# A change to a kernel

A Trainium2 kernel in Tile. Each change is traced through the code before it is run; then its result is given, and at the end why.

## The inputs

From the reference program:

~~~python
D_MODEL = 1024
BATCH = 1
SEQ = 256
DEPTH = 2
MEM_LEN = 256
D_RG = 1024
RG_BLOCKS = 4
RG_BLOCK = D_RG // RG_BLOCKS
RG_C = 8.0
CONV_W = 4
D_ML = 1024
ML_HEADS = 4
ML_HEAD_DIM = D_ML // ML_HEADS
ML_CHUNK = 128
D_XA = 1024
XA_HEADS = 4
XA_HEAD_DIM = D_XA // XA_HEADS
N_BRANCH = 3
N_IN = 2 * D_RG + 2 * D_ML + 2 * ML_HEADS + D_XA + N_BRANCH * D_MODEL
D_FF = 3584
N_EXPERTS = 8
TOP_K = 2
MOE_BLOCK = 128
N_DENSE = (DEPTH + 1) // 2
N_MOE = DEPTH // 2
EPS = 1e-6
DEPTH_2 = 1
GRID_W = 64
DILATED_GROUPS = ((128, 1), (512, 4), (2048, 16))
N_GROUPS_A = len(DILATED_GROUPS)
HEADS_PER_GROUP_A = 8
HEAD_DIM_A = 64
N_HEADS_A = N_GROUPS_A * HEADS_PER_GROUP_A
GROUP_WIDTH_A = HEADS_PER_GROUP_A * HEAD_DIM_A
A_QKV_WIDTH = 3 * N_HEADS_A * HEAD_DIM_A
BAND_BLK = 64
N_HEADS_B = 8
N_KV_B = 2
GQA_GROUP_B = N_HEADS_B // N_KV_B
HEAD_DIM_B = 128
B_Q_WIDTH = N_HEADS_B * HEAD_DIM_B
B_KV_WIDTH = N_KV_B * HEAD_DIM_B
ROPE_THETA = 10000.0
Q_BLOCK = 128
N_BRANCHES = 2
def setup_inputs(seed=0):
    out = dict(first_inputs(seed))
    for name, value in second_inputs(seed + 1).items():
        if name != "x":
            out[name + "_2"] = value
    return out
def setup_inputs(seed=0):
    import zlib
    import numpy as np
    out = dict(_drawn_inputs(seed))
    spreads = {}
    factors = {'rg_b_a': 8.0,
     'rg_b_x': 4.617,
     'ml_b_i': 64.0,
     'mem_norm_g': 7.066,
     'mix_norm_2': 6.999,
     'b_gate_2': 8.0,
     'q_norm_2': 8.0,
     'k_norm_2': 8.0,
     'ffn2_norm_2': 2.901}
    for name, (base, spread) in spreads.items():
        noise = np.random.default_rng([zlib.crc32(name.encode()), seed]).standard_normal(out[name].shape)
        drawn = base * np.exp(spread * noise) if base else spread * noise
        out[name] = jnp.asarray(drawn.astype(out[name].dtype))
    for name, factor in factors.items():
        out[name] = (out[name] * factor).astype(out[name].dtype)
    return out
~~~

## The kernel

This version passes the check below. Parts that the changes do not touch are left out, as marked.

~~~python
import math
from contextlib import ExitStack
import numpy as np
import concourse.bass as bass
import concourse.tile as tile
from concourse import mybir
F32 = mybir.dt.float32
F32R = mybir.dt.float32r
I32 = mybir.dt.int32
U32 = mybir.dt.uint32
AF = mybir.ActivationFunctionType
OP = mybir.AluOpType
AX = mybir.AxisListType
P = 128
# ... lines 15 to 25 left out
RAW_BUFS = 4
SPLIT_BUFS = 3
LOOK = 2
def _ws(w, cols=256):
    k, n = w.shape
# ... lines 31 to 33 left out
def _ws_down(w):
    k, n = w.shape
# ... lines 36 to 62 left out
    at, n = {}, 0
# ... lines 64 to 68 left out
        at[name] = n
# ... lines 70 to 74 left out
    at, n = {}, 0
    for name, w in CST:
        at[name] = (n, w)
        n += w
    return at, n
def _constants():
    at, n = _cst_index()
    c = np.zeros((P, n), np.float32)
    def put(name, a):
        o, w = at[name]
        c[:a.shape[0], o:o + w] = a
# ... lines 86 to 114 left out
    at, n = _prm_index()
# ... lines 116 to 149 left out
    a["f0w2"] = _ws_down(f["ffn_w2"][0])
    for nm in ("w1", "w3"):
        w = f["moe_" + nm][0]
        a["m" + nm] = np.ascontiguousarray(
            w.reshape(8, 2, 4, P, FFB, 512).transpose(0, 4, 1, 3, 2, 5)).reshape(8 * FFB * 2, P, 2048)
    w = f["moe_w2"][0]
    a["mw2"] = np.ascontiguousarray(
        w.reshape(8, FFB, 4, P, 2, 512).transpose(0, 1, 4, 3, 2, 5)).reshape(8 * FFB * 2, P, 2048)
    for i in (1, 2):
        a[f"f{i}w1"], a[f"f{i}w3"] = _ws(f[f"ffn{i}_w1_2"][0]), _ws(f[f"ffn{i}_w3_2"][0])
        a[f"f{i}w2"] = _ws_down(f[f"ffn{i}_w2_2"][0])
    w = f["w_in_2"][0]
    pa = w[:, :4608].reshape(D, 3, 3, 4, 2, 64)
    qk = pa[:, :2].transpose(0, 3, 2, 1, 4, 5).reshape(D, 3072)
    pv = pa[:, 2].reshape(D, 3, 2, 256).transpose(0, 2, 1, 3).reshape(D, 1536)
    gq = w[:, 4608:5632].reshape(D, 8, P)[:, :, rp].reshape(D, 1024)
    gk = w[:, 5632:5888].reshape(D, 2, P)[:, :, rp].reshape(D, 256)
    a["win2"] = _ws(np.concatenate([qk, pv, gq, gk, w[:, 5888:]], 1))
    a["wa2"] = _ws(f["w_branch_a_2"][0])
    a["wb2"] = _ws(f["w_branch_b_2"][0])
    a["wo2"] = _ws(f["w_out_2"][0])
    perm = _perm()
    tab = np.concatenate([f["rel_bias_2"], np.full((1, 24), NEG, np.float32)], 0)
    ti = perm.reshape(2, P)
    bias = np.zeros((8, P, 2, 512), np.float32)
    for g, dil in enumerate((1, 4, 16)):
        for qt in range(2):
            q = ti[qt][:, None]
            k = (perm if g == 0 else ti[qt])[None, :]
            rel = k - q
            ok = (rel % dil == 0) & (np.abs(rel) <= 64 * dil)
            idx = np.where(ok, _buckets(np.where(ok, rel // dil, 0) * dil), 32)
            o, n = ((0, 256), (256, 128), (384, 128))[g]
            bias[:, :, qt, o:o + n] = tab[idx][:, :, g * 8:g * 8 + 8].transpose(2, 0, 1)
    a["bias2"] = bias.reshape(8, P, 1024)
    return a
class Step:
    def __init__(self, chunks, fn, hold=False):
        self.chunks = chunks
        self.fn = fn
        self.hold = hold
class Kernel:
    def __init__(self, tc, A, out, ctx):
        self.tc, self.nc, self.A, self.out = tc, tc.nc, A, out
        self.cst = ctx.enter_context(tc.tile_pool(name="cst", bufs=1))
        self.stream = ctx.enter_context(tc.tile_pool(name="stream", bufs=1))
        self.act = ctx.enter_context(tc.tile_pool(name="act", bufs=1))
        self.ps = ctx.enter_context(tc.tile_pool(name="ps", bufs=1, space=bass.MemoryType.PSUM))
        self.uid = 0
    def name(self, s):
        self.uid += 1
        return f"{s}_{self.uid}"
    def psum(self):
        return self.ps.tile([P, 512], F32, name=self.name("ps"), tag="ps", bufs=8)
    def t2k(self, dt=F32):
        return self.act.tile([P, 512], dt, name=self.name("a"), tag="a", bufs=self.n_act)
    def t1k(self, dt=F32):
        return self.act.tile([P, 256], dt, name=self.name("b"), tag="b", bufs=6)
    def small(self, n, dt=F32):
        return self.act.tile([P, n], dt, name=self.name("s"), tag=f"s{n}", bufs=16 if n <= 4 else 8 if n <= 16 else 3)
    def run(self, steps, small=False):
        nc = self.nc
        flat = [c for s in steps for c in s.chunks]
# ... lines 213 to 238 stand in the diff
                holds.append(n)
            n += len(s.chunks)
        used = 0
        for s in steps:
            if s.hold:
                holds.pop(0)
            need = used + len(s.chunks)
            look = min(len(flat), need + LOOK - 1, *holds[:1]) if s.chunks else 0
            load()
            while ns < look:
                do_split()
                ns += 1
                load()
            got = split[used:need]
            for i in range(used, need):
                split[i] = None
            used = need
            s.fn(*got)
    def mm3(self, out, lh, ll, rh, rl, first, last):
        mm = self.nc.tensor.matmul
        mm(out, lh, rh, start=first, stop=False)
        mm(out, lh, rl, start=False, stop=False)
        mm(out, ll, rh, start=False, stop=last)
    def tt(self, out, a, b, op=OP.mult):
        self.nc.vector.tensor_tensor(out=out, in0=a, in1=b, op=op)
    def stt(self, out, a, s, b, op0, op1):
        self.nc.vector.scalar_tensor_tensor(out, a, s, b, op0=op0, op1=op1)
    def ts(self, out, a, s1, s2=None, op0=OP.mult, op1=None):
        if op1 is None:
            self.nc.vector.tensor_scalar(out, a, s1, None, op0=op0)
        else:
            self.nc.vector.tensor_scalar(out, a, s1, s2, op0=op0, op1=op1)
    def actf(self, out, a, f, scale=1.0, bias=0.0, **kw):
        self.nc.scalar.activation(out, a, f, bias=bias, scale=scale, **kw)
    def split(self, src, hi, lo, scale=None):
        if scale is None:
            self.nc.scalar.copy(hi, src)
            self.tt(lo, src, hi.bitcast(F32), OP.subtract)
        else:
            self.actf(hi, src, AF.Identity, scale=scale)
            self.stt(lo, src, scale, hi.bitcast(F32), OP.mult, OP.subtract)
    def split_pair(self, src, hi, lo, scales):
        halves = [slice(m * T, (m + 1) * T) for m in range(2)]
        for s, c in zip(halves, scales):
            self.actf(hi[:, s], src[:, s], AF.Identity, scale=c)
        for s, c in zip(halves, scales):
            self.stt(lo[:, s], src[:, s], c, hi.bitcast(F32)[:, s], OP.mult, OP.subtract)
    def split2k(self, src, scale=None):
        hi, lo = self.t2k(F32R), self.t2k(F32R)
        self.split(src, hi, lo, scale)
        return hi, lo
    def rsqrt(self, src, n, scale):
        w = self.small(6 * n)
        v, vh, y, a = (w[:, i * n:(i + 1) * n] for i in range(4))
        ti = self.small(n, I32)
        self.ts(v, src, scale, EPS, OP.mult, OP.add)
        self.ts(ti, v.bitcast(I32), 1, None, OP.logical_shift_right)
        self.ts(vh, v, -0.5)
        self.ts(ti, ti, -1.0, float(0x5F3759DF), OP.mult, OP.add)
        cur = ti.bitcast(F32)
        for _ in range(3):
            self.tt(a, cur, cur)
            self.tt(a, a, vh)
            self.stt(y, a, 1.5, cur, OP.add, OP.mult)
            cur = y
        return y
    def rows(self, col):
        dg = self.t1k()
        for t in range(2):
            self.ts(dg[:, t * P:(t + 1) * P], self.ident, col[:, t:t + 1])
        p = self.psum()
        for t in range(2):
            self.nc.tensor.matmul(p[:, t * P:(t + 1) * P], self.ones, dg[:, t * P:(t + 1) * P],
                                  start=True, stop=True)
        return p[:, :T]
    def sumsq(self, m, src, acc):
        if m == 0:
            self.actf(acc, src, AF.Square)
        else:
            s = self.t1k()
            self.actf(s, src, AF.Square)
            self.tt(acc, acc, s, OP.add)
    def cols(self, acc, p, o=0):
        for t in range(2):
            self.nc.tensor.matmul(p[:, o + t:o + t + 1], acc[:, t * P:(t + 1) * P], self.ones[:, 0:1],
                                  start=True, stop=True)
    def rstd_cols(self, acc):
        p = self.psum()
        self.cols(acc, p)
        return self.rsqrt(p[:, :2], 2, 1.0 / D)
    def rstd_rows(self, acc):
        p = self.rows(self.rstd_cols(acc))
        r = self.t1k()
        self.nc.scalar.copy(r, p)
        return r
    def zmm(self, w, x, nk=DK, cols=256, koff=0, first=True, last=True, p=None, mo=0):
        hi, lo = w
        p = p or self.psum()
        nm = cols // P
        for k in range(nk):
            for m in range(nm):
                o = k * cols + m * P
                kk = koff + k
                self.mm3(p[:, (mo + m) * T:(mo + m + 1) * T], hi[:, o:o + P], lo[:, o:o + P],
                         self.fx(x[0], kk), self.fx(x[1], kk),
                         first and k == 0 and m == 0, last and k == nk - 1 and m == nm - 1)
        return p
    @staticmethod
    def fx(tiles, k):
        return tiles[k // 2][:, (k % 2) * T:(k % 2 + 1) * T]
    def zmm_tok(self, w, x):
        hi, lo = w
        p = self.psum()
        for t in range(2):
            for k in range(DK):
                xh = self.fx(x[0], k)[:, t * P:(t + 1) * P]
                xl = self.fx(x[1], k)[:, t * P:(t + 1) * P]
                self.mm3(p[:, t * T:(t + 1) * T], xh, xl, hi[:, k * T:(k + 1) * T], lo[:, k * T:(k + 1) * T],
                         k == 0, k == DK - 1)
        return p
    def prm(self, name, l=None, i=0, n=1, half=False):
        at = self.prm_at[name if l is None else (name, l)]
        return (self.prmh_t if half else self.prm_t)[:, at + i:at + i + n]
    def c(self, name):
        o, w = self.cst_at[name]
# ... lines 364 to 370 stand in the diff
        self.memt = [self.t2k() for _ in range(4)]
        for j in range(4):
            nc.sync.dma_start(self.memt[j].rearrange("p (k t) -> p k t", k=2), A["mem"][:, 2 * j:2 * j + 2, :])
        nc.scalar.dma_start(self.X, A["x"])
        self.Xt = [self.X[:, 2 * j:2 * j + 2, :] for j in range(4)]
        self.prm_t = self.cst.tile([P, npr], F32, name="prm")
        nc.gpsimd.dma_start(self.prm_t, A["prm"])
        self.cst_t = self.cst.tile([P, ncs], F32, name="cstt")
        nc.gpsimd.dma_start(self.cst_t, A["cst"])
        self.bif = self.cst.tile([P, 16], F32, name="bif")
        nc.gpsimd.dma_start(self.bif, A["bif"])
        self.rb = self.cst.tile([P, 8], F32, name="rb")
        nc.gpsimd.dma_start(self.rb, A["rb"])
        self.rw = self.cst.tile([P, DK, 8], F32, name="rw")
        nc.gpsimd.dma_start(self.rw, A["rw"])
        self.ident = self.c("ident")
        self.ones = self.cst.tile([P, P], F32, name="ones")
        nc.vector.memset(self.ones, 1.0)
        self.onesr = self.cst.tile([P, P], F32R, name="onesr")
        nc.scalar.copy(self.onesr, self.ones)
        self.ones4 = self.cst.tile([4, T], F32, name="ones4")
        nc.vector.memset(self.ones4, 1.0)
        self.prmh_t = self.cst.tile([P, npr], F32, name="prmh")
        self.ts(self.prmh_t, self.prm_t, 0.5)
        self.pad = self.cst.tile([P, 2, T], F32R, name="pad")
        z = self.t2k()
        nc.vector.memset(z, 0.0)
        nc.scalar.copy(z[:, 0:P], self.ident)
        nc.scalar.copy(z[:, T + P:], self.ident)
        nc.scalar.copy(self.pad, z.rearrange("p (a t) -> p a t", a=2))
        self.softplus()
    def log1p_exp_neg(self, e, out, tmp):
        s, s2 = tmp
        self.ts(s, e, 2.0, None, OP.add)
        self.nc.vector.reciprocal(s, s)
        self.tt(s, s, e)
        self.tt(s2, s, s)
        self.ts(out, s2, 1.0 / 17, 1.0 / 15, OP.mult, OP.add)
        for c in (13, 11, 9, 7, 5, 3, 1):
            self.tt(out, out, s2)
            self.ts(out, out, 1.0 / c, None, OP.add)
        self.stt(out, out, 2.0, s, OP.mult, OP.mult)
    def softplus(self):
        lam = self.prm("rg_lambda", 0, 0, 16)
        e, a, b, o = (self.cst.tile([P, 16], F32, name=f"sp{i}") for i in range(4))
        self.actf(e, lam, AF.Abs)
        self.actf(e, e, AF.Exp, scale=-1.0)
        self.log1p_exp_neg(e, o, (a, b))
        self.ts(a, lam, -1.0, 0.0, OP.mult, OP.max)
        self.tt(o, o, a, OP.add)
        self.m2sp = self.cst.tile([P, 16], F32, name="m2sp")
        self.m4sp = self.cst.tile([P, 16], F32, name="m4sp")
        self.ts(self.m2sp, o, -2.0)
        self.ts(self.m4sp, o, -4.0)
    def norm_scaled(self, g, rs):
        hs, ls = [], []
        for j in range(4):
            t = self.t2k()
            self.tt(t.rearrange("p (k t) -> p k t", k=2), self.X_pair(j), rs[:, None, :].to_broadcast([P, 2, T]))
            hi, lo = self.t2k(F32R), self.t2k(F32R)
            self.split_pair(t, hi, lo, [g[:, 2 * j + m:2 * j + m + 1] for m in range(2)])
            hs.append(hi)
            ls.append(lo)
# ... lines 434 to 441 left out
    def softmax_t(self, p, sums, n):
        r = self.small(n)
# ... lines 444 to 448 left out
    def mixer(self, l):
        nc, A = self.nc, self.A
        S = {}
        steps = []
        def step(chunks, fn):
            return Step(chunks, fn)
        wz = lambda i, c: A[f"wz{l}"][4 * i + c]
        def mem_prep():
            g = self.prm("mem_norm_g", l, 0, 8)
            hs, ls = [], []
            for j in range(4):
# ... lines 460 to 462 left out
                hs.append(hi)
                ls.append(lo)
# ... lines 465 to 504 left out
        def gate(b, c):
            def fn(w):
                p = self.zmm(w, S["h"])
                g = self.t2k()
                for m in range(2):
                    s = slice(m * T, (m + 1) * T)
# ... lines 511 to 520 left out
        def xs(h):
            def fn():
# ... lines 523 to 530 left out
                mx, sm = self.small(2), self.small(2)
# ... lines 532 to 534 left out
                for t in range(2):
                    s = slice(t * T, (t + 1) * T)
# ... lines 537 to 602 left out
        def ifgate():
            def fn(w):
                hi, lo = w
                p = self.psum()
                for k in range(DK):
                    o = slice(k * 8, k * 8 + 8)
# ... lines 609 to 613 left out
        def ifcols():
            def fn():
# ... lines 616 to 619 left out
                z = self.small(16)
# ... lines 621 to 624 left out
                w = self.small(40)
# ... lines 626 to 633 left out
        def ifcum():
            def fn():
# ... lines 636 to 641 left out
                B, q = self.small(8), self.small(8)
# ... lines 643 to 647 left out
        def ifrows():
            def fn():
# ... lines 650 to 655 left out
                R, em = r[:4, :T], r[:4, T:]
                nc.vector.tensor_tensor_scan(R, self.ones4, p[:4, :T], 0.0, op0=OP.mult, op1=OP.max)
                self.tt(em, p[:4, T:], R, OP.add)
                self.actf(em, em, AF.Exp, scale=-1.0)
                self.ts(em, em, 3e38, None, OP.min)
                self.ts(R, R, -1.0)
                S["row"] = r
            return step([], fn)
        def ifem():
            def fn():
# ... lines 666 to 669 left out
                S["em"] = self.small(8)
                nc.vector.tensor_copy(S["em"], p[:, :8])
            return step([], fn)
        def mq(h):
            def fn(w):
# ... lines 675 to 677 left out
                for i, key in enumerate(("q", "k")):
                    p = self.psum()
                    for m in range(2):
                        for k in range(2):
                            o = (i * 2 + k) * 256 + m * P
                            s = slice(k * T, (k + 1) * T)
# ... lines 684 to 687 left out
                for t in range(2):
                    for k in range(2):
                        o = (4 + k) * 256
                        s = slice(k * T + t * P, k * T + (t + 1) * P)
# ... lines 692 to 695 left out
        def ms(h):
            def fn():
# ... lines 698 to 703 left out
                for t in range(2):
                    for d in range(2):
                        o = d * T + t * P
                        s = slice(d * T, (d + 1) * T)
# ... lines 708 to 711 left out
                for t in range(2):
                    s = slice(t * T, (t + 1) * T)
# ... lines 714 to 718 left out
        def mn(h):
            def fn():
# ... lines 721 to 727 left out
                for d in range(2):
                    for t in range(2):
                        o = t * T + d * P
                        s = slice(t * T, (t + 1) * T)
                        self.mm3(p[:, d * T:(d + 1) * T], vh[:, o:o + P], vl[:, o:o + P], wh[:, s], wl[:, s],
                                 t == 0, t == 1)
                S["den", h] = self.small(2)
# ... lines 735 to 746 left out
        def mc(h):
            def fn():
                p = self.psum()
                self.cols(S.pop(("sq", h)), p)
                r, v = S.pop(("den", h)), self.small(2)
                self.tt(v, p[:, :2], r)
                self.tt(v, v, r)
                S["rml", h] = self.small(2)
# ... lines 755 to 767 left out
        def rgw(cc):
            def fn(w):
                hi, lo = w
                for bl in range(2):
# ... lines 772 to 774 left out
                    for g, bn in enumerate(("rg_b_a", "rg_b_x")):
                        p = self.psum()
                        for m in range(2):
                            for k in range(2):
                                o = ((bl * 2 + g) * 2 + k) * 256 + m * P
                                s = slice(k * T, (k + 1) * T)
# ... lines 781 to 783 left out
                        for m in range(2):
                            s = slice(m * T, (m + 1) * T)
                            self.actf(t[:, s], p[:, s], AF.Tanh, scale=0.5,
                                      bias=self.prm(bn, l, 2 * j + m, half=True))
                        th.append(t)
                    tr, ti = th
                    E, t = self.t2k(), self.t2k()
                    for m in range(2):
                        s = slice(m * T, (m + 1) * T)
# ... lines 793 to 805 left out
        def rgscan():
            def fn():
                for j in range(4):
                    self.actf(S["t", j], S["t", j], AF.Sqrt, scale=-1.0)
                for j in range(4):
# ... lines 811 to 813 left out
                    for m in range(2):
                        s = slice(m * T, (m + 1) * T)
# ... lines 816 to 875 left out
    def ffn_post(self, g):
        S = {"h": ([], [])}
        def post(m):
            if m == 0:
                self.new_acc()
            if m % 2 == 0:
                S["h"][0].append(self.t2k(F32R))
                S["h"][1].append(self.t2k(F32R))
# ... lines 884 to 890 left out
    def ffn(self, name, nff, S, alpha, post):
# ... lines 892 to 894 left out
        seq = []
# ... lines 896 to 905 left out
        def mid():
# ... lines 907 to 916 left out
            H[0].append(hi)
            H[1].append(lo)
        nk = nff // P // 2
        def down(m, h):
# ... lines 921 to 928 left out
            return Step([A[name + "w2"][2 * m + h][:, :nk * P]], fn)
        for j in range(n):
            seq.append(Step([A[name + "w1"][j]], up1))
            if j == 0:
                seq.append(Step([], cols))
            seq.append(Step([A[name + "w3"][j]], up3))
            if j == 0:
                seq.append(Step([], rows))
            seq.append(Step([], mid))
# ... lines 938 to 940 left out
    def moe_post(self):
        S = {"xg": []}
        g = self.prm("norm_ffn_g", 1, 0, 8)
        def post(m):
            if m == 0:
                self.new_acc()
            if m % 2 == 0:
                S["xg"].append(self.t2k())
# ... lines 949 to 951 left out
    def moe_logits(self, S, c):
        def fn():
# ... lines 954 to 956 left out
            if c % 2 == 0:
                S["xT", c // 2] = [self.psum() for _ in range(2)]
# ... lines 959 to 964 left out
                for t in range(2):
                    x = self.fx(S["xg"], k)[:, t * P:(t + 1) * P]
                    nc.tensor.transpose(S["xT", k // 4][t][:, (k % 4) * P:(k % 4 + 1) * P], x, self.ident)
        return Step([], fn)
    def moe_route(self, S):
        nc = self.nc
        R = {}
        rs = S["rs"]
        p = S["lg"]
        lt = self.cst.tile([P, 16], F32, name="logits")
        v8 = self.cst.tile([P, 16], F32, name="v8")
        i8 = self.cst.tile([P, 16], U32, name="i8")
        i8f = self.cst.tile([P, 16], F32, name="i8f")
        g12 = self.cst.tile([P, 8], F32, name="g12")
        mk = self.cst.tile([P, 16], F32, name="mk")
        m1 = self.cst.tile([P, 16], F32, name="m1")
        m2 = self.cst.tile([P, 16], F32, name="m2")
        gm = self.cst.tile([P, 16], F32, name="gm")
        for t in range(2):
            s = slice(8 * t, 8 * t + 8)
            self.stt(lt[:, s], p[:, s], rs[:, t:t + 1], self.rb, OP.mult, OP.add)
            nc.vector.max(v8[:, s], lt[:, s])
            nc.vector.max_index(i8[:, s], v8[:, s], lt[:, s])
        nc.vector.tensor_copy(i8f, i8)
        for t in range(2):
            s = slice(8 * t, 8 * t + 8)
            a = 8 * t
            self.ts(m1[:, s], self.c("iota8"), i8f[:, a:a + 1], None, OP.is_equal)
            self.stt(mk[:, s], self.c("iota8"), i8f[:, a + 1:a + 2], m1[:, s], OP.is_equal, OP.add)
        p = self.psum()
        tri = self.c("tri")
        nc.tensor.matmul(p[:, 0:8], tri, mk[:, 0:8], start=True, stop=True)
        nc.tensor.matmul(p[:, 8:16], self.ones, mk[:, 0:8], start=True, stop=False)
        nc.tensor.matmul(p[:, 8:16], tri, mk[:, 8:16], start=False, stop=True)
        nc.tensor.matmul(p[:, 16:24], self.ones, mk[:, 0:8], start=True, stop=False)
        nc.tensor.matmul(p[:, 16:24], self.ones, mk[:, 8:16], start=False, stop=True)
        R["pos"] = self.cst.tile([P, 24], F32, name="pos")
        nc.vector.tensor_copy(R["pos"], p[:, :24])
        mc = self.cst.tile([1, 1], F32, name="mc")
        nc.vector.tensor_reduce(mc, R["pos"][0:1, 16:24], axis=AX.X, op=OP.max)
        R["cnt"] = self.cst.tile([1, 1], I32, name="cnt")
        nc.vector.tensor_copy(R["cnt"], mc)
        R["mk"] = mk
        xh = [[self.t2k(F32R) for _ in range(2)] for _ in range(2)]
        xl = [[self.t2k(F32R) for _ in range(2)] for _ in range(2)]
        for q in range(2):
            for t in range(2):
                self.split(S["xT", q][t], xh[t][q], xl[t][q], rs[:, t:t + 1])
        for t in range(2):
            s = slice(8 * t, 8 * t + 8)
            a = 8 * t
            d, e, g1, g2 = (g12[:, 4 * t + i:4 * t + i + 1] for i in range(4))
            self.tt(d, v8[:, a + 1:a + 2], v8[:, a:a + 1], OP.subtract)
            self.actf(e, d, AF.Exp)
            self.ts(g1, e, 1.0, None, OP.add)
            nc.vector.reciprocal(g1, g1)
            self.tt(g2, g1, e)
            self.ts(gm[:, s], m1[:, s], g1, None, OP.mult)
            self.tt(m2[:, s], mk[:, s], m1[:, s], OP.subtract)
            self.stt(gm[:, s], m2[:, s], g2, gm[:, s], OP.mult, OP.add)
        gs = self.cst.tile([P, 2, 16], F32R, name="gs")
        for t in range(2):
            s = slice(8 * t, 8 * t + 8)
            self.split(gm[:, s], gs[:, t, 0:8], gs[:, t, 8:16])
        R["gs"] = gs
        R["x"] = xh, xl
        return R
    def moe_pass(self, R, base, tail=None, more=None):
        nc, A = self.nc, self.A
        S = {}
        def prep(pr):
            def fn():
                sel = self.t2k(F32R)
                pos, mk = R["pos"], R["mk"]
                io = self.c("iota")
                for t in range(2):
                    for j in range(2):
                        e = 2 * pr + j
                        o = sel[:, t * T + j * P:t * T + (j + 1) * P]
                        if base:
                            sh = self.small(1)
                            self.ts(sh, pos[:, t * 8 + e:t * 8 + e + 1], -float(base), None, OP.add)
                        else:
                            sh = pos[:, t * 8 + e:t * 8 + e + 1]
                        self.ts(o, io, sh, mk[:, t * 8 + e:t * 8 + e + 1], OP.is_equal, OP.mult)
                xh, xl = R["x"]
                xg = [self.t2k(F32R) for _ in range(DK)]
                for k in range(DK):
                    p = self.psum()
                    q, o = k // 4, (k % 4) * P
                    for i, x in enumerate((xh, xl)):
                        for t in range(2):
                            nc.tensor.matmul(p[:, i * T:(i + 1) * T], x[t][q][:, o:o + P], sel[:, t * T:(t + 1) * T],
                                             start=t == 0, stop=t == 1)
                    nc.scalar.copy(xg[k], p)
                for j in range(2):
                    e = 2 * pr + j
                    S["xg", e] = xg
                    p = self.psum()
                    for t in range(2):
                        s = sel[:, t * T + j * P:t * T + (j + 1) * P]
                        nc.tensor.matmul(p[:, :T], s, self.pad[:, t, :], start=t == 0, stop=t == 1)
                    for t in range(2):
                        s = sel[:, t * T + j * P:t * T + (j + 1) * P]
                        nc.tensor.matmul(p[:, T:T + 16], s, R["gs"][:, t, :], start=t == 0, stop=t == 1)
                    st = self.t1k(F32R)
                    nc.scalar.copy(st, p[:, :T])
                    gt = self.small(1)
                    gh = self.small(1)
                    nc.vector.tensor_copy(gh, p[:, T + 8 + e:T + 9 + e])
                    self.tt(gt, p[:, T + e:T + e + 1], gh, OP.add)
                    S["st", e], S["gt", e] = st, gt
            return Step([], fn)
        def up(e, f, i, kh):
            def fn(w):
                hi, lo = w
                j = e % 2
                xg = S["xg", e]
                if kh == 0:
                    S["pu", i] = self.psum()
                p = S["pu", i]
                for k in range(4):
                    kk = kh * 4 + k
                    xh = xg[kk][:, j * P:(j + 1) * P]
                    xl = xg[kk][:, T + j * P:T + (j + 1) * P]
                    o = slice(k * 512, (k + 1) * 512)
                    self.mm3(p, xh, xl, hi[:, o], lo[:, o], kk == 0, kk == DK - 1)
                if kh == 1 and i == 0:
                    S["th"] = self.t2k()
                    self.actf(S["th"], p, AF.Tanh, scale=0.5)
                    self.stt(S["th"], S["th"], 1.0, p, OP.add, OP.mult)
                if kh == 1 and i == 1:
                    t = S.pop("th")
                    self.tt(t, t, p)
                    S["hm", e, f] = t
            return Step([A["mw3" if i else "mw1"][(e * FFB + f) * 2 + kh]], fn)
        def tr(e, f):
            def fn():
                h = S.pop(("hm", e, f))
                p = self.psum()
                for k in range(4):
                    nc.tensor.transpose(p[:, k * P:(k + 1) * P], h[:, k * P:(k + 1) * P], self.ident)
                S["ht", e, f] = self.split2k(p, 0.5)
            return Step([], fn)
        def down(e, f, n):
            def fn(w):
                hi, lo = w
                hh, hl = S["ht", e, f]
                if f == 0:
                    S["y", n] = self.psum()
                for k in range(4):
                    s = slice(k * P, (k + 1) * P)
                    o = slice(k * 512, (k + 1) * 512)
                    self.mm3(S["y", n], hh[:, s], hl[:, s], hi[:, o], lo[:, o], f == 0 and k == 0,
                             f == FFB - 1 and k == 3)
                if f == FFB - 1:
                    S["ys", e, n] = self.split2k(S.pop(("y", n)), S["gt", e])
            return Step([A["mw2"][(e * FFB + f) * 2 + n]], fn)
        def scatter(e):
            def fn():
                st = S.pop(("st", e))
                for c in range(4):
                    yh, yl = S["ys", e, c // 2]
                    p = self.psum()
                    for m in range(2):
                        o = (c % 2) * 256 + m * P
                        nc.tensor.matmul(p[:, m * T:(m + 1) * T], yh[:, o:o + P], st, start=True, stop=False)
                        nc.tensor.matmul(p[:, m * T:(m + 1) * T], yl[:, o:o + P], st, start=False, stop=True)
                    self.tt(self.X_pair(c), self.X_pair(c), p.rearrange("p (m t) -> p m t", m=2), OP.add)
                    if e == N_EXP - 1 and tail:
                        tail(c)
            return Step([], fn)
        seq = []
        if base:
            for e in range(N_EXP):
                if e % 2 == 0:
                    seq.append(prep(e // 2))
                for f in range(FFB):
                    seq += [up(e, f, 0, 0), up(e, f, 0, 1), up(e, f, 1, 0), up(e, f, 1, 1), tr(e, f),
                            down(e, f, 0), down(e, f, 1)]
                seq.append(scatter(e))
            return seq
        seq.append(prep(0))
        prev = None
        for e in range(N_EXP):
            for f in range(FFB):
                seq += [up(e, f, 0, 0), up(e, f, 0, 1)]
                if prev:
                    seq.append(tr(*prev))
                seq += [up(e, f, 1, 0)]
                if f == 1 and e:
                    seq.append(scatter(e - 1))
                if f == 3 and e % 2 and e < N_EXP - 1:
# ... lines 1158 to 1164 stand in the diff
        seq += [tr(*prev), down(*prev, 0), down(*prev, 1), scatter(N_EXP - 1)]
        return seq
    def second_start(self):
        S = {"h": ([], [])}
        gf, g1 = self.prm("final_norm_g", None, 0, 8), self.prm("ffn1_norm_2", None, 0, 8)
        natural = lambda m: self.X[:, m, :].rearrange("p (a c r) -> p r c a", c=4, r=4)
        permuted = lambda t: t.rearrange("p (r c a) -> p r c a", r=4, c=4)
        def tail(c):
            if c == 0:
                S["x"] = [self.t2k() for _ in range(4)]
                S["acc"] = [self.t1k() for _ in range(2)]
            hi, lo = self.t2k(F32R), self.t2k(F32R)
            S["h"][0].append(hi)
            S["h"][1].append(lo)
            for m in (2 * c, 2 * c + 1):
                self.actf(permuted(self.fx(S["x"], m)), natural(m), AF.Identity, scale=gf[:, m:m + 1])
            self.split_pair(S["x"][c], hi, lo, [g1[:, m:m + 1] for m in (2 * c, 2 * c + 1)])
            for m in (2 * c, 2 * c + 1):
                for acc, src, view in ((S["acc"][0], natural(m), permuted), (S["acc"][1], self.fx(S["x"], m), lambda t: t)):
                    s = self.t1k() if m else acc
                    self.actf(view(s), src, AF.Square)
                    if m:
                        self.tt(acc, acc, s, OP.add)
        def cols():
            p = self.psum()
            for i in range(2):
                self.cols(S["acc"][i], p, 2 * i)
            S["c"] = self.small(4)
            r, v = S["c"][:, 0:2], S["c"][:, 2:4]
            self.ts(r, self.rsqrt(p[:, 0:2], 2, 1.0 / D), 1.0)
            self.tt(v, p[:, 2:4], r)
            self.tt(v, v, r)
            self.tt(v, self.rsqrt(v, 2, 1.0 / D), r)
        def rows():
            r = S.pop("c")
            S["rs"] = self.t1k()
            self.nc.scalar.copy(S["rs"], self.rows(r[:, 2:4]))
            p = self.rows(r[:, 0:2])
            self.Xt = [t.rearrange("p (k t) -> p k t", k=2) for t in S["x"]]
            for j in range(4):
                self.tt(self.Xt[j], self.Xt[j], p[:, None, :].to_broadcast([P, 2, T]))
        S["hooks"] = cols, rows
        return S, tail
    def mixer2(self, S):
        nc, A = self.nc, self.A
        win = A["win2"]
        def x_cols():
            S["col"] = self.small(2)
            self.ts(S["col"], self.rstd_cols(self.acc), 1.0)
        def x_rows():
            S["rs"] = self.t1k()
            nc.scalar.copy(S["rs"], self.rows(S["col"]))
        def scaled(p):
            t = self.t2k()
            self.tt(t.rearrange("p (m t) -> p m t", m=2), p.rearrange("p (m t) -> p m t", m=2),
                    S["rs"][:, None, :].to_broadcast([P, 2, T]))
            return t
        def scaled_tok(p, r=True):
            hi = self.t2k(F32R if r else F32)
            lo = self.t2k(F32R) if r else None
            if r:
                self.split_pair(p, hi, lo, [S["col"][:, t:t + 1] for t in range(2)])
            else:
                for t in range(2):
                    s = slice(t * T, (t + 1) * T)
                    self.actf(hi[:, s], p[:, s], AF.Identity, scale=S["col"][:, t:t + 1])
            return (hi, lo) if r else hi
        def qk(hp, g):
# ... lines 1233 to 1242 left out
            return Step([win[hp * 3 + g]], fn)
        def vv(hpp, g, now=True):
# ... lines 1245 to 1248 left out
            return Step([win[12 + hpp * 3 + g]], fn)
        def vvs(hpp, g):
            def fn():
                S["v", hpp, g] = scaled_tok(S["v", hpp, g], g == 0)
            return Step([], fn)
        def ds(h):
            hp, off = h // 2, 64 * (h % 2)
            r = slice(off, off + 64)
            def fn():
                b = [self.t2k() for _ in range(2)]
# ... lines 1259 to 1261 left out
                sm = self.small(2)
                mx = self.small(2)
                es = []
                for t in range(2):
                    p = self.psum()
                    q = slice(t * P, (t + 1) * P)
                    k = slice(T + t * P, T + (t + 1) * P)
# ... lines 1269 to 1277 left out
                    es.append(e)
                S["e", h] = es, self.softmax_t(None, sm, 2)
            return Step([], fn)
        def dt(h):
# ... lines 1282 to 1296 left out
            return Step([], fn)
        def dv(h):
            hp, off = h // 2, 64 * (h % 2)
            r = slice(off, off + 64)
            def fn():
# ... lines 1302 to 1305 left out
                for kb in range(2):
                    s = slice(kb * T, (kb + 1) * T)
                    v = slice(kb * T + o, kb * T + o + P)
                    self.mm3(p[:, :T], vh[:, v], vl[:, v], ph[:, s], pl[:, s], kb == 0, False)
                for t in range(2):
                    for g in range(2):
                        v = slice(t * T + o, t * T + o + P)
# ... lines 1313 to 1318 left out
                s = slice((hp % 2) * T, (hp % 2 + 1) * T)
                self.split(p[r, :T], hi[r, s], lo[r, s])
            return Step([], fn)
# ... lines 1322 to 1332 left out
        def gk():
            def fn(w):
                S["gk"], S["gksq"] = rope(scaled(self.zmm(w, S["h"])), self.prm("k_norm_2"))
            return Step([win[22]], fn)
        def gk2():
# ... lines 1338 to 1342 left out
            return Step([], fn)
        def gk3():
            def fn():
                a, r = S["gk"], S.pop("gkc")
                for j in range(2):
                    s = slice(j * T, (j + 1) * T)
                    self.tt(a[:, s], a[:, s], self.rows(r[:, 2 * j:2 * j + 2]))
                S["gk"] = self.split2k(a)
            return Step([], fn)
        def gv():
            def fn(w):
                S["gv"] = scaled_tok(self.zmm_tok(w, S["h"]))
            return Step([win[23]], fn)
        def gq(c):
# ... lines 1357 to 1359 left out
            return Step([win[18 + c]], fn)
        def gq2(c):
            def fn():
# ... lines 1363 to 1365 left out
                S["gs", c] = self.small(4)
                self.ts(S["gs", c], self.rsqrt(pc[:, :4], 4, 1.0 / 128), 128.0 ** -0.5)
            return Step([], fn)
        def gs(h):
            c, j, hk = h // 2, h % 2, h // 4
            def fn():
# ... lines 1372 to 1374 left out
                for t in range(2):
                    o = j * T + t * P
                    s = slice(hk * T, (hk + 1) * T)
                    self.mm3(p[:, t * T:(t + 1) * T], qh[:, o:o + P], ql[:, o:o + P], kh[:, s], kl[:, s], True, True)
                mx, sm = self.small(2), self.small(2)
# ... lines 1380 to 1383 left out
                for t in range(2):
                    s = slice(t * T, (t + 1) * T)
# ... lines 1386 to 1388 left out
            return Step([], fn)
        def gt(h):
# ... lines 1391 to 1393 left out
            return Step([], fn)
        def gpv(h):
            hk = h // 4
            def fn():
# ... lines 1398 to 1400 left out
                for kb in range(2):
                    s = slice(kb * T, (kb + 1) * T)
# ... lines 1403 to 1407 left out
                s = slice((h % 2) * T, (h % 2 + 1) * T)
                self.split(p[:, :T], hi[:, s], lo[:, s])
            return Step([], fn)
        def gate(b, c):
            def fn(w):
                g = scaled(self.zmm(w, S["h"]))
                for m in range(2):
                    s = slice(m * T, (m + 1) * T)
# ... lines 1416 to 1418 left out
            return Step([win[24 + 4 * b + c]], fn)
        def branch(b, c):
# ... lines 1421 to 1433 left out
            return Step([A["wa2" if b == 0 else "wb2"][c]], fn)
        def wout(c, post):
            def fn(w):
                x = tuple([S["mgs", i][j] for i in range(4)] for j in range(2))
                p = self.zmm(w, x)
                self.tt(self.X_pair(c), self.X_pair(c), p.rearrange("p (m t) -> p m t", m=2), OP.add)
                for m in range(2):
                    post(2 * c + m)
            return Step([A["wo2"][c]], fn)
        seq = [vv(0, 0, False), Step([], x_cols), vv(0, 1, False), Step([], x_rows), vvs(0, 0), vvs(0, 1), vv(0, 2),
               qk(0, 0), qk(0, 1), qk(0, 2), gk(),
               ds(0), qk(1, 0), gk2(), ds(1), qk(1, 1), dt(0), gv(), gk3(), dt(1), dv(0), qk(1, 2), dv(1), gq(0),
               ds(2), qk(2, 0), gq2(0), ds(3), qk(2, 1), dt(2), gq(1), dt(3), dv(2), qk(2, 2), dv(3), vv(1, 0), gq2(1),
               vv(1, 1), gq(2), ds(4), qk(3, 0), gq2(2), ds(5), qk(3, 1), dt(4), vv(1, 2), dt(5), qk(3, 2), dv(4),
               gq(3), dv(5), ds(6), gate(0, 0), gq2(3), ds(7), gate(0, 1), dt(6), dt(7), gs(0), gate(0, 2),
               dv(6), gt(0), dv(7), gs(1), gate(0, 3), gpv(0), gt(1), gs(2)]
        fill = [f(c) for c in range(4) for f in (lambda c: branch(0, c), lambda c: gate(1, c))]
        for h in range(2, 8):
            seq += [fill.pop(0), gpv(h - 1), gt(h)]
            if h < 7:
                seq.append(gs(h + 1))
        seq += [fill.pop(0), gpv(7)] + fill
        seq += [branch(1, c) for c in range(4)]
        return seq, wout
    def finish(self):
        nc = self.nc
        rs = self.rstd_rows(self.acc)
        g = self.prm("final_norm_2", None, 0, 8)
        for m in range(DK):
            o = self.t1k()
            self.stt(o, self.xm(m), g[:, m:m + 1], rs, OP.mult, OP.mult)
            (nc.sync if m % 2 else nc.scalar).dma_start(self.out[:, m, :], o)
    def load_mem(self):
        self.memt = [self.t2k() for _ in range(4)]
        for j in range(4):
            self.nc.gpsimd.dma_start(self.memt[j].rearrange("p (k t) -> p k t", k=2),
                                     self.A["mem"][:, 2 * j:2 * j + 2, :])
    def build(self, upto=99):
        nc = self.nc
        self.setup()
        st = lambda f: Step([], f)
        def first_norm():
            for m in range(DK):
                self.norm_post(m)
        steps = [st(first_norm)]
        seq, wout, _ = self.mixer(0)
        f0, post0 = self.ffn_post(self.prm("norm_ffn_g", 0, 0, 8))
        steps += seq + [wout(c, post0) for c in range(4)]
        if upto > 1:
            ff = self.ffn("f0", D_FF, f0, 1.0, self.norm_post)
            seq, wout, prep = self.mixer(1)
            steps += ff[:-16] + [st(self.load_mem)] + ff[-16:-6] + [st(prep)] + ff[-6:]
        if upto > 2:
            S, post = self.moe_post()
            steps += seq
            for c in range(4):
                steps += [wout(c, post)] + ([self.moe_logits(S, c - 1)] if c else [])
        if upto > 3:
            R = {}
            f1, tail = self.second_start()
            def cols():
                S["rs"] = self.rstd_cols(self.acc)
            def route():
                R.update(self.moe_route(S))
            def more():
                cnt = nc.values_load(R["cnt"][0:1, 0:1], min_val=0, max_val=T)
# ... lines 1500 to 1506 stand in the diff
        if upto > 5:
            seq, wout = self.mixer2(hm)
            f2, post2 = self.ffn_post(self.prm("ffn2_norm_2", None, 0, 8))
            steps += seq + [wout(c, post2) for c in range(4)]
        if upto > 6:
            steps += self.ffn("f2", D_FF2, f2, 0.5, self.norm_post)
        self.run(steps)
        if upto > 7:
            self.finish()
        else:
            nc.sync.dma_start(self.out, self.X)
def hybrid_stack(tc, A, out, upto=99):
    with ExitStack() as ctx:
        Kernel(tc, A, out, ctx).build(upto)
def kernel(**inputs):
    import concourse.bacc as _bacc
    import concourse.tile as _tile
    from concourse import mybir as _mybir
    from concourse.bass_utils import run_bass_kernel_spmd as _run
    arrays = {k: np.ascontiguousarray(v) for k, v in layout(inputs).items()}
    nc = _bacc.Bacc("TRN2", target_bir_lowering=False, num_devices=1)
    A = {k: nc.dram_tensor(f"in_{k}", v.shape, _mybir.dt.from_np(v.dtype), kind="ExternalInput").ap()
         for k, v in arrays.items()}
    out = nc.dram_tensor("out", (P, DK, T), F32, kind="ExternalOutput").ap()
    with _tile.TileContext(nc) as tc:
        hybrid_stack(tc, A, out)
    r = _run(nc, [{f"in_{k}": v for k, v in arrays.items()}], core_ids=[0])
    y = r.results[0]["out"]
    y = y.transpose(1, 0, 2).reshape(D, T)
    res = np.empty((1, T, D), np.float32)
    res[0, _perm()] = y.T
    return res
~~~

## The check

Each version is built for the chip and then run in the instruction-level simulator with its race detector on. The run must end, and the outputs must be finite and agree with the reference within bounds. A version can fail by a data race, a semaphore race, a deadlock, NaN or inf, wrong values, a read of memory that it has not written, or a refusal by the build. The simulator fills memory that was never written with NaN and refuses most reads of bytes that still belong to an earlier tile. Tile gives a tile its slot at its first write; tiles of one tag take their slots in the order in which the code first writes them, while other ready work may be reordered; a deadlock over slots is found when the kernel is built.

## Change 1, to the kernel above

~~~diff
--- before.py
+++ after.py
@@ -213,26 +213,28 @@
         raw, split = [], []
         ns = 0
         def load():
-            while len(raw) < min(len(flat), ns + (1 if small else RAW_BUFS)):
+            while not small and len(raw) < min(len(flat), ns + RAW_BUFS):
                 ap = flat[len(raw)]
                 e = ap.shape[-1]
-                if small:
-                    parts = [slice(o, o + 512) for o in range(0, e, 512)]
-                    t = [self.t2k() for _ in parts]
-                else:
-                    parts = [slice(0, e)]
-                    t = [self.stream.tile([P, 2048], F32, name=self.name("w"), tag="w", bufs=RAW_BUFS)[:, :e]]
-                for x, s in zip(t, parts):
-                    nc.sync.dma_start(x, ap[:, s])
-                raw.append(list(zip(t, parts)))
+                t = self.stream.tile([P, 2048], F32, name=self.name("w"), tag="w", bufs=RAW_BUFS)[:, :e]
+                nc.sync.dma_start(t, ap)
+                raw.append(t)
         def do_split():
             hi = self.stream.tile([P, 2048], F32R, name=self.name("wh"), tag="wh", bufs=SPLIT_BUFS)
             lo = self.stream.tile([P, 2048], F32R, name=self.name("wl"), tag="wl", bufs=SPLIT_BUFS)
-            for t, s in raw[ns]:
+            e = flat[ns].shape[-1]
+            w = 512 if small else e
+            for s in (slice(o, o + w) for o in range(0, e, w)):
+                if small:
+                    t = self.t2k()
+                    nc.sync.dma_start(t, flat[ns][:, s])
+                else:
+                    t = raw[ns]
                 nc.scalar.copy(hi[:, s], t)
                 self.tt(lo[:, s], t, hi.bitcast(F32)[:, s], OP.subtract)
             split.append((hi, lo))
-            raw[ns] = None
+            if not small:
+                raw[ns] = None
         holds, n = [], 0
         for s in steps:
             if s.hold:
@@ -364,7 +366,7 @@
         return self.cst_t[:, o:o + w]
     def setup(self):
         nc, A = self.nc, self.A
-        self.n_act = 41
+        self.n_act = 46
         self.prm_at, npr = _prm_index()
         self.cst_at, ncs = _cst_index()
         self.X = self.cst.tile([P, DK, T], F32, name="X")
@@ -1158,7 +1160,7 @@
                     seq.append(prep((e + 1) // 2))
                 seq += [up(e, f, 1, 1)]
                 if (e, f) == (0, 0):
-                    pass
+                    seq.append(more)
                 if prev:
                     seq += [down(*prev, 0), down(*prev, 1)]
                 prev = (e, f)
@@ -1500,7 +1502,7 @@
                 with self.tc.If(cnt > SLOTS):
                     self.run(self.moe_pass(R, SLOTS), small=True)
             steps += [st(cols), self.moe_logits(S, 3), st(route)]
-            steps += [Step([], more, hold=True)]+self.moe_pass(R, 0, tail)
+            steps += self.moe_pass(R, 0, tail, Step([], more, hold=True))
         if upto > 4:
             hm, postm = self.ffn_post(self.prm("mix_norm_2", None, 0, 8))
             steps += self.ffn("f1", D_FF2, f1, 0.5, postm)
~~~

### Trace

1. Hunks in order.
 - `load()` in `run`: becomes a no-op when `small`; otherwise one [P, 2048] "w" tile per chunk, loaded by `nc.sync.dma_start(t, ap)`.
 - `do_split()`: when `small`, cuts the chunk in 512-column pieces, each into a fresh `t2k` (tag "a"), loaded and split there; otherwise takes `raw[ns]`. Writes "wh"/"wl".
 - `self.n_act`: 41 to 46, tag "a", 2 KiB per slot.
 - `moe_pass`, `base == 0`: `pass` becomes `seq.append(more)` at `(e, f) == (0, 0)`.
 - `build`: the overflow step is passed as the fourth argument instead of standing in front of the pass.

2. `load()` and `do_split()`, normal mode. At the start ns = 0, so four chunks go to the four "w" slots. `do_split` has e = flat[0].shape[-1], w = e, and `range(0, e, w)` gives the one slice 0:e. `hi[:, 0:e]` gets a copy of `t`, which is itself `[:, :e]`. Before, the source was `ap[:, slice(0, e)]`, the same two-dimensional [P, e] access. A shorter chunk, `[:, :nk*P]` in an FFN down, gives e = nk*128 on both sides. `raw[ns] = None` stays in this mode; after `ns += 1` the next `load()` writes chunk 4, whose slot comes free once the two readers of chunk 0 are done. The last trip has `len(raw) == len(flat)` and stops. Normal mode is unchanged.

3. `do_split()`, small mode. Do `raw` or `ns` get out of step? `raw` stays empty, and both its index and its clearing sit under `not small`. Chunks are `A["mw1"][i]`, `A["mw3"][i]`, `A["mw2"][i]`, all [P, 2048]: slices 0:512, 512:1024, 1024:1536, 1536:2048. Each `t` is [P, 512], fully written by its DMA, then read by the scalar copy and the vector subtract. The four slices cover `hi` and `lo` completely, so the matmuls at `o = k*512` read only written columns. The operands are SBUF and fp32/fp32r as before, and the DMA is a plain load without a cast on the sync queue. The reads wait on the DMA through Tile's own dependency tracking. Nothing is left unwritten here.

4. The new place of `more`. First trip of the loop: e = 0, f = 0 gives `prep(0)`, `up(0,0,0,0)`, `up(0,0,0,1)`, no `tr` since prev is None, `up(0,0,1,0)`, no scatter, no second prep, `up(0,0,1,1)`, then `more`; prev becomes (0, 0). Later trips do not match the condition. In the nested call `base` is SLOTS, and the branch `if base:` returns before `more` is touched, so its None is never appended. In the outer call the value is a Step, so `s.chunks`, `s.hold` and `s.fn()` all exist. `R` is filled by `route` earlier, and `R["cnt"]` is written there.

5. Does the outer stream hold split tiles across the If? The hold records n = the number of chunks before `more`. At `up(0,0,1,1)`, `need` equals that n, and `look = min(len(flat), need + 1, n)` is n, so nothing is split ahead. At `more` itself `s.chunks` is empty, `look` is 0, and `got` is the empty list. All three "wh" and "wl" slots can be free for the nested run, because the last outer readers are matmuls that precede the If. Up to four "w" tiles are loaded ahead and stay live over the If. The nested run takes no "w" tile at all, since it loads into "a". That question closes with `while not small`.

6. Tag "a" over the If, where a deadlock would come from. Outer tiles with readers after it: `R["x"]`, 2 + 2 + 2 + 2 = 8; the eight `xg` of pair 0, needed by expert 0 f = 1 to the end and by expert 1; `S["hm", 0, 0]`, the same tile as `th`, needed by `tr(0, 0)`. That is 17. `sel` has its last reader in `prep(0)`. The four tiles of `S["xg"]` from `moe_post` were last read by the logits steps.
 Nested run at `prep(0)`: `sel` plus 8 `xg` = 9, total 26. In `up`: one `th` and one load piece. At `tr`: `hm` plus 2 `ht`. At the last f: `ht` 2, `ys` 2 then 4, one load piece on top of 8 `xg`. Roughly 17 + 8 + 2 + 4 + 1 = 32, plus a margin for the one chunk split ahead, whose pieces die inside their own `do_split`. At `prep(1)` the previous nested `xg` tiles have no further reader. 46 slots exceed this. Every slot wait is for a reader earlier in program order, so no cycle forms.

7. Other tags. "b", 6 slots: the outer `st` of experts 0 and 1 stay live until their scatters; the nested pass holds two more per pair, and they are popped at each scatter. 2 + 2 live, at most 6 with overlap. "s1", 16 slots: two outer `gt` live; a nested prep writes four `sh`, two `gh`, two `gt`, so 10 at the outside. PSUM, 8 slots: both `pu` banks have their last reads in the Tanh/stt and the `tt` that produce `hm`, all before the If, so no outer bank is open. No accumulation group spans the branch either: `kk == DK - 1` stops the group of i = 1 just before.

8. Values. The nested scatter adds to `X_pair(c)`, then the outer scatters add to the same. Before, the nested sums came first; now they still precede `scatter(0)`, which appears at e = 1, f = 1. Nothing between reads X: `prep` gathers from `R["x"]` and `up` reads `xg`. `tail` runs only under `e == N_EXP - 1 and tail`, in the outer pass. The nested call has its own `S = {}`, so `S["pu", i]`, `S["st", e]` and `S["hm", ...]` do not overwrite outer entries. `R["pos"]`, `R["mk"]` and `R["gs"]` are only read. If the branch is not taken, the tiles kept over it are untouched.

9. Ordering around the branch. Could outer work after the If slip into it? Tile schedules the If content as a unit, so `tr(0, 0)` and the following splits do not slip into it. The four weight DMAs issued before it write slots that no nested instruction names. X, written inside and outside, is one tracked tile.

10. Space. Five more slots cost 5 * 2 = 10 KiB per partition. Known parts: "w" 32, "wh" 24, "wl" 24, "a" 92, "b" 6, X 8 = 186 KiB, against about 208 KiB usable per the Trainium skill's SBUF page. The constant tables' widths (`_cst_index`, `_prm_index`) are in lines left out, so the total cannot be formed; about 22 KiB remain for the constants and the small tags. This is a residual doubt, not a finding.

11. Weighing. No step met a fault. The riskiest new access is the nested pass taking "a" tiles while 17 outer ones are held across the branch; `self.n_act = 46` against a need of about 32 closes it, and the hold's `*holds[:1]` keeps the split slots free. The only open point is a build refusal for space, from constants not visible. The forecast is that the version passes.

Verdict before the run: it passes the check (chance of passing: 84 in 100).

### Result

The version deadlocked.

~~~text
DeadlockException: Deadlock detected!
Tile s_1547_12309 (needed by I-12307, BassTileConditionalBlock from kernel.py::1502) is waiting for a slot of tag 's1' of pool 'act' (bufs=16); only 2 of that tag's slots are held (by s_1528_12206, s_1532_12217), but this control-flow block can't start until as many are free as its body uses.
Tile w_4096_23868 (needed by I-23869, InstDMACopy from kernel.py::220) is waiting for a slot of tag 'w' of pool 'stream' (bufs=4); all of that tag's slots are held by w_1490_11972, w_1536_12225, w_1540_12244, w_1544_12265.
If the tiles on a line above must be live at the same time, raise bufs= for their tag or give some of them another tag.
  line 1533, in kernel: with _tile.TileContext(nc) as tc:
~~~

## Trying a fix

The conditional block at `kernel.py::1502` needs more of the 16 `s1` slots than are free while `s_1528_12206` and `s_1532_12217` are held. Counting names identifies these as the outer `gt` tiles of experts 0 and 1, and `s_1547_12309` as the first nested `sh`. Each `gt` is read by the last down step, behind the block, so neither side can go first. The `w` line is a consequence. `seq.append(more)` after `prep(0)` set it off; step 7 compared live counts instead of the block's entry claim. The same likely hits the two `st` tiles in `b` and, in `a`, eight `xg` tiles plus `hm`. Everything held over the block, except `R["x"]`, which the passing version also held, needs tags the nested pass never uses; enlarging tags may only enlarge the claim.

~~~diff
--- before.py
+++ after.py
@@ -24,5 +24,5 @@
 SLOTS = 128
 GELU_C = math.sqrt(2.0 / math.pi)
-RAW_BUFS = 4
+RAW_BUFS = 3
 SPLIT_BUFS = 3
 LOOK = 2
@@ -206,4 +206,6 @@
     def t1k(self, dt=F32):
         return self.act.tile([P, 256], dt, name=self.name("b"), tag="b", bufs=6)
+    def held(self, n, dt, tag, bufs):
+        return self.act.tile([P, n], dt, name=self.name(tag), tag=tag, bufs=bufs)
     def small(self, n, dt=F32):
         return self.act.tile([P, n], dt, name=self.name("s"), tag=f"s{n}", bufs=16 if n <= 4 else 8 if n <= 16 else 3)
@@ -367,5 +369,5 @@
     def setup(self):
         nc, A = self.nc, self.A
-        self.n_act = 46
+        self.n_act = 41
         self.prm_at, npr = _prm_index()
         self.cst_at, ncs = _cst_index()
@@ -1051,5 +1053,6 @@
                         self.ts(o, io, sh, mk[:, t * 8 + e:t * 8 + e + 1], OP.is_equal, OP.mult)
                 xh, xl = R["x"]
-                xg = [self.t2k(F32R) for _ in range(DK)]
+                keep = more is not None and pr == 0
+                xg = [self.held(512, F32R, "k2", DK + 1) if keep else self.t2k(F32R) for _ in range(DK)]
                 for k in range(DK):
                     p = self.psum()
@@ -1070,7 +1073,7 @@
                         s = sel[:, t * T + j * P:t * T + (j + 1) * P]
                         nc.tensor.matmul(p[:, T:T + 16], s, R["gs"][:, t, :], start=t == 0, stop=t == 1)
-                    st = self.t1k(F32R)
+                    st = self.held(T, F32R, "k1", 2) if keep else self.t1k(F32R)
                     nc.scalar.copy(st, p[:, :T])
-                    gt = self.small(1)
+                    gt = self.held(1, F32, "k0", 2) if keep else self.small(1)
                     gh = self.small(1)
                     nc.vector.tensor_copy(gh, p[:, T + 8 + e:T + 9 + e])
@@ -1093,5 +1096,6 @@
                     self.mm3(p, xh, xl, hi[:, o], lo[:, o], kk == 0, kk == DK - 1)
                 if kh == 1 and i == 0:
-                    S["th"] = self.t2k()
+                    keep = more is not None and (e, f) == (0, 0)
+                    S["th"] = self.held(512, F32, "k2", DK + 1) if keep else self.t2k()
                     self.actf(S["th"], p, AF.Tanh, scale=0.5)
                     self.stt(S["th"], S["th"], 1.0, p, OP.add, OP.mult)
~~~

At the block, `a` holds only `R["x"]`, as in the passing version, and `s1` and `b` hold nothing from pair 0; the nested pass takes no `k0`, `k1` or `k2`. The nine `k2` slots cost 18 KiB and `k1` 2 KiB; `n_act` back at 41 returns 10 and `RAW_BUFS` at 3 returns 8. The counted total is 188 KiB instead of 186, of about 208. Space for constants and small tags in left-out lines is the main risk. Chance of passing: 77 in 100.

The patched version was refused by the build.

~~~text
ValueError: Not enough space for pool "act" with 111.5625 kb per partition, max_allocated=0 in MemoryType.SB. There was 110.75 kb per partition left
  Pool allocated at kernel.py:196
  line 1538, in kernel: hybrid_stack(tc, A, out)
  line 1525, in hybrid_stack: with ExitStack() as ctx:
~~~

### A second try, on top of the first

The run neither confirms nor refutes the first cause: the build refused the version for space and reported no deadlock, so the patch fell short in its space count. Pool `act` asks for 111.5625 KiB per partition and 110.75 is left, 0.8125 too much. Of that request `a` takes 82, `k2` 18, `k1` 2 and `b` 6. Of the printed `stream` tags, `w` takes three slots of 8 KiB, `wh` and `wl` 24 each. The held tiles must stay out of the nested pass's tags, and fewer `a` slots or `b` slots could starve steps in left-out lines. The `w` depth is free to give: `load()` needs only chunk `ns` present, each `w` tile dies in its own split, and no hold keeps one. `RAW_BUFS` at 2 returns 8 KiB.

~~~diff
--- before.py
+++ after.py
@@ -24,5 +24,5 @@
 SLOTS = 128
 GELU_C = math.sqrt(2.0 / math.pi)
-RAW_BUFS = 3
+RAW_BUFS = 2
 SPLIT_BUFS = 3
 LOOK = 2
~~~

About 118.75 KiB are then left for the 111.5625 asked, so the pool fits with some 7 KiB over. Two `w` slots allow one chunk being split and one being loaded; the slot of a chunk comes free after its copy and subtract, so no cycle forms. The remaining risk is the first cause itself, if the block still counts a tile held outside, or a tag in left-out lines. Chance of passing: 82 in 100.

The patched version passed the check.

The pass confirms that freeing the nested pass's tags of pair 0's tiles ends the deadlock, for the check, with no run on a chip; it cures the fault. It gives up read-ahead, `RAW_BUFS` from 4 to 2, and the five extra `a` slots. No run tested `k2`, `k1` and `k0` alone, so whether `a` or `b` also blocked is open. "No hold keeps one" is false: read-ahead `w` tiles stay live over the block.

## Why change 1 failed

The rule that decides the case is the message's: a control-flow block can't start until as many slots of a tag are free as its body uses. With 14 of 16 `s1` slots free, the body counts for more than 14. Its four preps write 4 `sh`, 2 `gt` and 2 `gh` each, 32 in all. How the block arrives at its count is not printed. It is not the plain number of tiles written: in the patched version `R["x"]` holds 8 of the 41 `a` slots over the block, and the body writes far more `a` tiles than the other 33. Before the change the If stood in front of `prep(0)`, when no outer `gt`, `st` or `xg` existed.

On a chip. The build stops while the instructions are being ordered, so no program exists and nothing reaches a chip.

The trace in hindsight. Step 7 went wrong: "two outer `gt` live" and "so 10 at the outside". It compared tiles live at one time with 16, as if the branch's contents drew slots one by one. The block waits for its whole need before it starts.

Step 6 made the same mistake with "Every slot wait is for a reader earlier in program order". The outer `gt`, `st` and `xg` have readers later than the If. Step 11 then took the need of about 32 from step 6 as closing the question. Step 9 already had the premise, that Tile schedules the If as a unit, but it was not joined to steps 6 and 7. Asking which tiles written by `prep(0)` are read only after `more` would have shown the pair.

Step 5 was right that "w" tiles loaded ahead stay live over the If. The patched version also reads ahead before its If, with two slots, and passes, because the nested pass takes no "w" tile.

To carry over. When a Tile `If` is moved into the middle of a pass, list for each pool tag used in its body the tiles written before it that still have a reader after it, whether or not they are also read earlier. The slots left free must cover all that the block claims before it starts, and a peak of live tiles counted by hand in written order can be less than that claim.
